# A change to a kernel

A Trainium2 kernel in Tile for eight cores. Each change is traced through the code before it is run; then its result is given, and at the end why.

## The inputs

From the reference program:

~~~python
D_MODEL = 1024
BATCH = 1
SEQ = 2048
DEPTH = 1
MIX_WIDTH = D_MODEL
SB_WIDTH = D_MODEL // 2
SB_HEADS = 8
SB_HEAD_DIM = SB_WIDTH // SB_HEADS
POOL_WIDTH = MIX_WIDTH - SB_WIDTH
POOL_WINDOWS = (2, 4, 8, 16)
POOL_GROUPS = len(POOL_WINDOWS)
POOL_GROUP_DIM = POOL_WIDTH // POOL_GROUPS
IN_WIDTH = 3 * SB_WIDTH + POOL_WIDTH
D_FF = -(-8 * D_MODEL // (3 * 256)) * 256
Q_BLOCK = 128
N_MOD = 6
EPS = 1e-6
kernel_name = "hybrid_stickbreak_pool_block"
_drawn_inputs = setup_float32
def setup_float32(seed: int = 0) -> dict:
    key = jax.random.key(0)
    ks = jax.random.split(key, 16)
    f32 = jnp.float32
    def nrm(k, shape, fan_in):
        return jax.random.normal(k, shape, f32) * fan_in ** -0.5
    def gain(k):
        return 1.0 + 0.05 * jax.random.normal(k, (DEPTH, D_MODEL), f32)
    return {
        "x": jax.random.normal(ks[0], (BATCH, SEQ, D_MODEL), f32),
        "c": jax.random.normal(ks[1], (BATCH, D_MODEL), f32),
        "w_cond": nrm(ks[2], (DEPTH, D_MODEL, N_MOD * D_MODEL), D_MODEL),
        "b_cond": 0.01 * jax.random.normal(ks[3], (DEPTH, N_MOD * D_MODEL), f32),
        "g_mix_pre": gain(ks[4]),
        "g_mix_post": gain(ks[5]),
        "w_in": nrm(ks[6], (DEPTH, D_MODEL, IN_WIDTH), D_MODEL),
        "w_pool": nrm(ks[7], (DEPTH, POOL_GROUPS, POOL_GROUP_DIM, POOL_GROUP_DIM), POOL_GROUP_DIM),
        "pool_scale": 1.0 + 0.1 * jax.random.normal(ks[8], (DEPTH, POOL_WIDTH), f32),
        "w_out": nrm(ks[9], (DEPTH, MIX_WIDTH, D_MODEL), MIX_WIDTH),
        "g_ffn_pre": gain(ks[10]),
        "g_ffn_post": gain(ks[11]),
        "w_gate": nrm(ks[12], (DEPTH, D_MODEL, D_FF), D_MODEL),
        "w_up": nrm(ks[13], (DEPTH, D_MODEL, D_FF), D_MODEL),
        "w_down": nrm(ks[14], (DEPTH, D_FF, D_MODEL), D_FF),
    }
def setup_float32(seed=0):
    import zlib
    import numpy as np
    out = dict(_drawn_inputs(seed))
    spreads = {}
    factors = {'b_cond': 3.724}
    for name, (base, spread) in spreads.items():
        noise = np.random.default_rng([zlib.crc32(name.encode()), seed]).standard_normal(out[name].shape)
        drawn = base * np.exp(spread * noise) if base else spread * noise
        out[name] = __import__('jax').numpy.asarray(drawn.astype(out[name].dtype))
    for name, factor in factors.items():
        out[name] = (out[name] * factor).astype(out[name].dtype)
    return out
def setup_inputs():
    return {k: jnp.asarray(v).astype(jnp.bfloat16) for k, v in setup_float32(0).items()}
~~~

## The kernel

This version passes the check below.

~~~python
import numpy as np
import ml_dtypes
from concourse import mybir
import concourse.bass as bass
from concourse.masks import make_identity
from concourse.libnrt import PhysicalAddress, get_dma_mask_from_physical, logical_to_physical_core_id
A = mybir.AluOpType
F = mybir.ActivationFunctionType
AX = mybir.AxisListType
BF = mybir.dt.bfloat16
F32 = mybir.dt.float32
EPS = 1e-6
WINS = (2, 4, 8, 16)
NFF = 22
NKT = 8
def input_shard_spec():
    eight = ("core_a", "core_b", "hbm")
    return {"w_cond": (None, eight, None), "c": (None, eight)}
def _bands():
    main = np.zeros((8, 2, 128, 4, 128), np.float32)
    halo = np.zeros((8, 3, 128, 4, 128), np.float32)
    j = np.arange(128)
    for r in range(8):
        for c in range(2):
            t = c * 1024 + r * 128 + j
            for g, win in enumerate(WINS):
                cnt = np.minimum(t + 1, win).astype(np.float32)
                for i in range(128):
                    main[r, c, i, g] = np.where((i <= j) & (i > j - win), 1.0 / cnt, 0.0) - (i == j)
                for p in range(16):
                    row = np.where(p - 16 > j - win, 1.0 / cnt, 0.0)
                    if r > 0:
                        halo[r, c, (r - 1) * 16 + p, g] = row
                    elif c == 1:
                        halo[r, 2, 7 * 16 + p, g] = row
    t = np.concatenate([main, halo], axis=1).transpose(0, 2, 1, 3, 4).reshape(1024, 5 * 512)
    return np.ascontiguousarray(t.astype(ml_dtypes.bfloat16))
def kernel(tc, ins, outs):
    with tc.manual_schedule(engines={mybir.EngineType.PE, mybir.EngineType.Activation, mybir.EngineType.DVE, mybir.EngineType.Pool, mybir.EngineType.SP}):
        _body(tc, ins, outs)
def _body(tc, ins, outs):
    nc = tc.nc
    G = [list(range(8))]
    out = outs[0]
    x = ins["x"]
    w_in = ins["w_in"]
    bands_d = nc.inline_tensor(_bands(), name="bands")
    A2A = dict(rearrange="R p S f -> S p R f")
    AG = dict(repeat="R p f -> S p R f")
    HAL = dict(repeat="R p f -> S (R p) f")
    def coll(dsts, srcs, pats):
        with tc.collective(replica_groups=G, shared_outs=dsts, sems=1) as cc:
            yield
            n = 0
            for d, src, pat in zip(dsts, srcs, pats):
                n += cc.remote_dma_broadcast_einops(d, src, remote_sem=cc.sems[0], **pat)
            cc.wait_inc(cc.sems[0], n, acquire=dsts)
        yield
    with tc.sbuf_pool(name="sb", bufs=1) as sb, tc.psum_pool(name="ps", bufs=1) as ps:
        def pd():
            return ps.tile([128, 512], F32, name="d", bufs=2)
        def pg():
            return ps.tile([128, 512], F32, name="g", bufs=2)
        def pz():
            return ps.tile([128, 512], F32, name="z", bufs=2)
        def pt():
            return ps.tile([128, 512], BF, name="t", bufs=1)
        def pat():
            return ps.tile([128, 512], BF, name="avb", tag="av", bufs=1)
        def pa():
            return ps.tile([128, 512], F32, name="av", tag="av", bufs=1)
        regA = sb.tile([128, 22528], BF, name="regA")
        win_t = regA[:, 0:16384].rearrange("p (k f) -> p k f", k=8)
        wc_t = regA[:, 16384:22528]
        wup = regA[:].rearrange("p (k f) -> p k f", k=8)
        wgate_t = sb.tile([128, 22528], BF, name="wgate")
        wgate = wgate_t[:].rearrange("p (k f) -> p k f", k=8)
        wout = sb.tile([128, 8, 1024], BF, name="wout")
        wpool = sb.tile([128, 4, 128], BF, name="wpool")
        xs = sb.tile([128, 2, 1024], BF, name="xs")
        band = sb.tile([128, 5, 4, 128], BF, name="band", tag="bx", bufs=1)
        ident = sb.tile([128, 128], BF, name="ident")
        onesb = sb.tile([128, 128], BF, name="onesb")
        onesf = sb.tile([128, 1], F32, name="onesf")
        nhalf = sb.tile([128, 1], F32, name="nhalf")
        maskb = sb.tile([128, 128], BF, name="maskb")
        ccol = sb.tile([128, 1], BF, name="ccol")
        vrow = sb.tile([128, 128], BF, name="vrow")
        vcol = sb.tile([128, 128], F32, name="vcol")
        rcvs = sb.tile([128, 3072], BF, name="rcvs")
        rcv = [rcvs[:, c * 1536:(c + 1) * 1536].rearrange("p (r f) -> p r f", r=8) for c in range(2)]
        kk = sb.tile([128, 2048], BF, name="kk")
        us = [sb.tile([128, 512], BF, name=f"us{c}") for c in range(2)]
        hal = [sb.tile([128, 512], BF, name=f"hal{c}") for c in range(2)]
        jk = sb.tile([128, 512], BF, name="jk")
        mods = sb.tile([128, 48], F32, name="mods")
        acol = sb.tile([128, 2, 8], F32, name="acol")
        sc = sb.tile([128, 1], BF, name="sc")
        sg0 = sb.tile([128, 1], F32, name="sg0")
        nc.vector.memset(nhalf[:], -0.5)
        nc.scalar.activation(sg0[:], nhalf[:], F.Sigmoid)
        nc.vector.memset(onesb[:], 1.0)
        nc.vector.memset(onesf[:], 1.0)
        nc.vector.memset(vrow[:], 0.0)
        nc.vector.memset(us[0][:], 0.0)
        make_identity(nc, ident[:])
        wrm = pd()
        def warm(n):
            for _ in range(n):
                nc.tensor.matmul(wrm[:], lhsT=onesb[:], rhs=us[0][:], start=True, stop=True)
        warm(10)
        nc.sync.dma_start(out=ccol[:], in_=ins["c"][0, :].rearrange("(p o) -> p o", o=1))
        nc.sync.dma_start(out=wc_t[:, 0:1024], in_=ins["w_cond"][0, :, 0:1024])
        nc.sync.dma_start(out=wc_t[:, 1024:2048], in_=ins["w_cond"][0, :, 1024:2048])
        pid = nc.sync.partition_id()
        nc.sync.dma_start(out=xs[:, 0], in_=x[0, bass.ds(pid * 128, 128), :])
        nc.scalar.dma_start(out=vrow[0:48, :], in_=ins["b_cond"][0, :].rearrange("(r f) -> r f", f=128))
        for i, n in enumerate(("g_mix_pre", "g_mix_post", "g_ffn_pre", "g_ffn_post")):
            nc.scalar.dma_start(out=vrow[48 + 8 * i:56 + 8 * i, :], in_=ins[n][0, :].rearrange("(r f) -> r f", f=128))
        nc.scalar.dma_start(out=vrow[80:84, :], in_=ins["pool_scale"][0, :].rearrange("(r f) -> r f", f=128))
        def load_win(k):
            nc.sync.dma_start(out=win_t[:, k, 0:1536], in_=w_in[0, k * 128:(k + 1) * 128, 0:1536])
        load_win(0)
        def ms_tile():
            return sb.tile([128, 1], F32, name="ms", bufs=4)
        def rstd_a(ms):
            t = sb.tile([128, 1], F32, name="rt", bufs=2)
            if len(ms) == 1:
                nc.vector.tensor_scalar(t[:], ms[0], EPS, None, A.add)
            else:
                nc.vector.tensor_scalar(t[:], ms[0], ms[1], EPS, A.add, A.add)
            return t
        def rstd_b(t):
            r = sb.tile([128, 1], F32, name="rr", bufs=2)
            nc.gpsimd.tensor_tensor(r[:], t[:], nhalf[:], A.pow)
            return r
        def transp8(src_bf, alt=False):
            tps = [pt(), ps.tile([128, 512], BF, name="db", tag="d", bufs=2) if alt else pat()]
            for k in range(8):
                nc.tensor.transpose(tps[k // 4][:, (k % 4) * 128:(k % 4 + 1) * 128], src_bf[:, k * 128:(k + 1) * 128], ident[:])
            return tps
        def evac_mod(tps, a, sh):
            hT = sb.tile([128, 8, 128], BF, name="hT", bufs=2)
            for k in range(4):
                nc.scalar.activation(hT[:, k], tps[0][:, k * 128:(k + 1) * 128], F.Identity, bias=sh[:, k:k + 1], scale=a[:, k:k + 1])
                j = k + 4
                nc.vector.tensor_scalar(hT[:, j], tps[1][:, k * 128:(k + 1) * 128], a[:, j:j + 1], sh[:, j:j + 1], A.mult, A.add)
            return hT
        nc.scalar.activation(sg0[:], ccol[:], F.Sigmoid)
        nc.vector.tensor_tensor(sc[:], ccol[:], sg0[:], A.mult)
        def mod_mm(lo, hi, tile):
            for j in range(lo, hi):
                nc.tensor.matmul(tile[:, j - lo:j - lo + 1], lhsT=wc_t[:, j * 128:(j + 1) * 128], rhs=sc[:], start=True, stop=True)
        def mod_fin(lo, hi, mg):
            nc.vector.tensor_reduce(mods[:, lo:hi], mg[:].rearrange("p r f -> p f r"), AX.X, A.add)
            nc.vector.tensor_tensor(mods[:, lo:hi], mods[:, lo:hi], vcol[:, lo:hi], A.add)
        pm = pa()
        mod_mm(0, 16, pm)
        warm(4)
        msa = sb.tile([128, 16], F32, name="msa")
        mga = sb.tile([128, 8, 16], F32, name="mga")
        nc.vector.tensor_copy(msa[:], pm[:, 0:16])
        nc.vector.tensor_copy(win_t[:, 1, 0:1], msa[:, 0:1])
        load_win(1)
        nc.sync.dma_start(out=xs[:, 1], in_=x[0, bass.ds(pid * 128 + 1024, 128), :])
        for k in range(2, 8):
            load_win(k)
        def load_u(k):
            nc.sync.dma_start(out=win_t[:, k, 1536:2048], in_=w_in[0, k * 128:(k + 1) * 128, 1536:2048])
        for k in range(4):
            load_u(k)
        xns = []
        def x_chain(c):
            ms = [ms_tile(), ms_tile()]
            for h in range(2):
                nc.scalar.activation(jk[:], xs[:, c, h * 512:(h + 1) * 512], F.Square, scale=1.0 / 32, accum_out=ms[h][:])
            r = rstd_b(rstd_a([ms[0][:], ms[1][:]]))
            xn = sb.tile([128, 1024], BF, name="xn", bufs=1)
            nc.vector.tensor_scalar(xn[:], xs[:, c], r[:], None, A.mult)
            xns.append(xn)
        g0 = coll([mga[:]], [msa[:]], [AG])
        next(g0)
        next(g0)
        x_chain(0)
        for _ in g0:
            pass
        e1src = [[None], [None]]
        e1 = [coll([rcv[c][:]], e1src[c], [A2A]) for c in range(2)]
        next(e1[0])
        vtb = ps.tile([128, 512], BF, name="vtb", tag="g", bufs=2)
        nc.tensor.transpose(vtb[:, 0:128], vrow[:], ident[:])
        nc.vector.tensor_copy(vcol[:], vtb[:, 0:128])
        tp0 = transp8(xns[0])
        warm(3)
        mod_fin(0, 16, mga)
        nc.vector.scalar_tensor_tensor(acol[:, 0], mods[:, 8:16], 1.0, vcol[:, 48:56], A.add, A.mult)
        hT0 = evac_mod(tp0, acol[:, 0], mods[:, 0:8])
        x_chain(1)
        nc.gpsimd.memset(maskb[:], 0.0)
        nc.gpsimd.affine_select(maskb[:], maskb[:], [[-1, 128]], A.is_gt, -1e30, base=0, channel_multiplier=1)
        nc.gpsimd.memset(kk[64:128, :], 0.0)
        NM = 3
        mbuf = [sb.tile([128, 513], F32, name=f"m{i}") for i in range(NM)]
        pbuf = [sb.tile([128, 513], F32, name=f"P{i}") for i in range(4)]
        for i in range(NM):
            nc.vector.memset(mbuf[i][:, 512:513], 1.0)
        def proj_units(c, hT, mk):
            qp, kp = mk(), mk()
            vp = pg()
            for k in range(8):
                for h in range(8):
                    t = (qp, kp)[h // 4]
                    nc.tensor.matmul(t[:, (h % 4) * 128:(h % 4 + 1) * 128], lhsT=win_t[:, k, h * 128:(h + 1) * 128],
                                     rhs=hT[:, k], start=(k == 0 and h % 4 == 0), stop=(k == 7), skip_group_check=True)
                nc.tensor.matmul(vp[:], lhsT=hT[:, k], rhs=win_t[:, k, 1024:1536], start=(k == 0), stop=(k == 7))
                yield
            snd = sb.tile([128, 2048], BF, name="snd", tag="scr", bufs=1)[:, 0:1536].rearrange("p (h f) -> p h f", h=8)
            sv = snd.rearrange("p (a b) f -> p b a f", b=2)
            for b in range(2):
                nc.scalar.copy(sv[0:64, b, :, 0:128], qp[64 * b:64 * b + 64, :].rearrange("p (a t) -> p a t", a=4))
                nc.vector.tensor_copy(sv[64:128, b, :, 0:128], kp[64 * b:64 * b + 64, :].rearrange("p (a t) -> p a t", a=4))
            nc.scalar.copy(snd[:, :, 128:192], vp[:].rearrange("p (h f) -> p h f", h=8))
            if c == 0:
                nc.vector.memset(wc_t[:, 2048:2049], 0.0)
            e1src[c][0] = snd
            if c == 1:
                yield
            for _ in e1[c]:
                pass
            yield
        def copy_k(c):
            nc.vector.tensor_copy(kk[0:64, c * 1024:(c + 1) * 1024].rearrange("p (r t) -> p r t", r=8), rcv[c][64:128, :, 0:128])
        def u_units(c, hT):
            up = pg()
            for k in range(8):
                nc.tensor.matmul(up[:], lhsT=hT[:, k], rhs=win_t[:, k, 1536:2048], start=(k == 0), stop=(k == 7))
                if k % 2 == 1:
                    yield
            nc.scalar.copy(us[c][:], up[:])
            yield
        gg = []
        msb = sb.tile([128, 32], F32, name="msb")
        mgb = sb.tile([128, 8, 32], F32, name="mgb")
        xb = coll([mgb[:], hal[0][:]], [msb[:], us[0][112:128, :]], [AG, HAL])
        yb = coll([hal[1][:]], [us[1][112:128, :]], [HAL])
        def mods_b1():
            pm = pg()
            mod_mm(16, 48, pm)
            yield
            nc.scalar.copy(msb[:], pm[:, 0:32])
            yield
        def mods_b2():
            mod_fin(16, 48, mgb)
            nc.vector.scalar_tensor_tensor(acol[:, 1], mods[:, 32:40], 1.0, vcol[:, 64:72], A.add, A.mult)
            gcs = []
            for i, (mo, go) in enumerate(((16, 56), (40, 72))):
                gc = sb.tile([128, 8], BF, name=f"gc{i}")
                nc.vector.tensor_tensor(gc[:], mods[:, mo:mo + 8], vcol[:, go:go + 8], A.mult)
                gcs.append(gc)
            yield
            for i in range(2):
                if i == 1:
                    yield "gg0"
                g = sb.tile([128, 1024], BF, name=f"gg{i}")
                for h in range(2):
                    gp = pd()
                    for j in range(4):
                        k = h * 4 + j
                        nc.tensor.matmul(gp[:, j * 128:(j + 1) * 128], lhsT=gcs[i][:, k:k + 1].to_broadcast([128, 128]), rhs=ident[:], start=True, stop=True, skip_group_check=True)
                    nc.scalar.copy(g[:, h * 512:(h + 1) * 512], gp[:])
                gg.append(g)
                yield
        pieces = []
        for tb in range(16):
            L = (tb + 1) * 128
            top = (L - 1) // 512
            for j in range(top, -1, -1):
                lo, hi = j * 512, min(j * 512 + 512, L)
                pieces.append(dict(tb=tb, lo=lo, n=hi - lo, diag=hi == L, first=j == top, last=j == 0))
        NC0 = sum(p["tb"] < 8 for p in pieces)
        NP = len(pieces)
        avt = {}
        def att_z(q):
            p = pieces[q]
            tb, lo, n = p["tb"], p["lo"], p["n"]
            z = pd() if q < 4 else pz()
            nc.tensor.matmul(z[:, 0:n], lhsT=rcv[tb // 8][:, tb % 8, 0:128], rhs=kk[:, lo:lo + n], start=True, stop=not p["diag"], skip_group_check=True)
            if p["diag"]:
                nc.tensor.matmul(z[:, n - 128:n], lhsT=ident[:], rhs=maskb[:], start=False, stop=True, skip_group_check=True)
            nc.scalar.activation(mbuf[q % NM][:, 512 - n:512], z[:, 0:n], F.Sigmoid, scale=-0.125)
        def att_scan(q):
            p = pieces[q]
            n = p["n"]
            m = mbuf[q % NM]
            P = pbuf[q % 4]
            o = 512 - n
            nc.vector.tensor_tensor_scan(P[:, o:513][:, ::-1], m[:, o:513][:, ::-1], onesf[:].to_broadcast([128, n + 1]),
                                         1.0 if p["first"] else pieces[q - 1]["carry"], A.mult, A.mult)
            p["carry"] = P[:, o:o + 1]
        def att_sub(q):
            p = pieces[q]
            n = p["n"]
            P = pbuf[q % 4]
            o = 512 - n
            p["w"] = w = sb.tile([128, 512], BF, name="w", bufs=5)
            eng = nc.gpsimd
            eng.tensor_tensor(w[:, 0:n], P[:, o + 1:513], P[:, o:512], A.subtract)
        def att_T(q):
            p = pieces[q]
            n = p["n"]
            tp = pt()
            for b in range(n // 128):
                nc.tensor.transpose(tp[:, b * 128:(b + 1) * 128], p["w"][:, b * 128:(b + 1) * 128], ident[:])
            p["wT"] = wT = sb.tile([128, 512], BF, name="wT", bufs=3)
            nc.scalar.copy(wT[:, 0:n], tp[:, 0:n])
        def att_av(q):
            p = pieces[q]
            tb, lo, n = p["tb"], p["lo"], p["n"]
            c, i = tb // 8, tb % 8
            if c not in avt:
                avt[c] = pa()
            for b in range(n // 128):
                sblk = lo // 128 + b
                nc.tensor.matmul(avt[c][:, i * 64:(i + 1) * 64], lhsT=p["wT"][:, b * 128:(b + 1) * 128],
                                 rhs=rcv[sblk // 8][:, sblk % 8, 128:192],
                                 start=(p["first"] and b == 0), stop=(p["last"] and b == n // 128 - 1), skip_group_check=True)
        LT, LA = 4, 5
        snd2s = {}
        rcv2s = [sb.tile([128, 8, 64], BF, name=f"rcv2{c}") for c in range(2)]
        e2src = [[None], [None]]
        e2 = [coll([rcv2s[c][:]], e2src[c], [A2A]) for c in range(2)]
        def att_done(c):
            snd2s[c] = sb.tile([128, 8, 64], BF, name="snd2", bufs=1)
            nc.scalar.copy(snd2s[c][:].rearrange("p i f -> p (i f)"), avt[c][:])
            e2src[c][0] = snd2s[c][:]
            for _ in e2[c]:
                pass
        def att_steps():
            for s in range(NP + LA):
                if s < NP:
                    att_z(s)
                if 0 <= s - 1 < NP:
                    att_scan(s - 1)
                if 0 <= s - 2 < NP:
                    att_sub(s - 2)
                yield s, 0
                if 0 <= s - LA < NP:
                    att_av(s - LA)
                    if s - LA == NC0 - 1:
                        att_done(0)
                    if s - LA == NP - 1:
                        att_done(1)
                if 0 <= s - LT < NP:
                    att_T(s - LT)
                yield s, 1
        def pool_units(c, mixT):
            pp = pg()
            for g in range(4):
                gs = slice(g * 128, (g + 1) * 128)
                nc.tensor.matmul(pp[:, gs], lhsT=us[c][:, gs], rhs=band[:, c, g], start=True, stop=False, skip_group_check=True)
                if c == 0:
                    nc.tensor.matmul(pp[:, gs], lhsT=hal[0][:, gs], rhs=band[:, 2, g], start=False, stop=True, skip_group_check=True)
                else:
                    nc.tensor.matmul(pp[:, gs], lhsT=hal[1][:, gs], rhs=band[:, 3, g], start=False, stop=False, skip_group_check=True)
                    nc.tensor.matmul(pp[:, gs], lhsT=hal[0][:, gs], rhs=band[:, 4, g], start=False, stop=True, skip_group_check=True)
            pl = sb.tile([128, 512], BF, name="pl", bufs=1)
            nc.scalar.copy(pl[:], pp[:])
            yield
            py = pg()
            for g in range(4):
                gs = slice(g * 128, (g + 1) * 128)
                nc.tensor.matmul(py[:, gs], lhsT=wpool[:, g], rhs=pl[:, gs], start=True, stop=True, skip_group_check=True)
            for g in range(4):
                gs = slice(g * 128, (g + 1) * 128)
                nc.scalar.activation(mixT[:, 4 + g], py[:, gs], F.Copy, scale=vcol[:, 80 + g:81 + g])
            yield
        res = {}
        mixTs = [sb.tile([128, 8, 128], BF, name=f"mixT{c}") for c in range(2)]
        def mixer_units(c):
            mixT = mixTs[c]
            mx = [pd(), pd()] if c == 0 else [pz(), pz()]
            def mm(ks):
                for k in ks:
                    for h in range(2):
                        nc.tensor.matmul(mx[h][:], lhsT=mixT[:, k], rhs=wout[:, k, h * 512:(h + 1) * 512],
                                         start=(k == 4), stop=(k == 3))
            mm((4, 5))
            yield
            mm((6, 7))
            yield
            rcv2 = rcv2s[c]
            tp = pt()
            for k in range(4):
                nc.tensor.transpose(tp[:, k * 128:(k + 1) * 128], rcv2[:, 2 * k:2 * k + 2, :].rearrange("p a f -> p (a f)"), ident[:])
            nc.scalar.copy(mixT[:, 0:4].rearrange("p k t -> p (k t)"), tp[:, 0:512])
            yield
            mm((0, 1))
            mm((2, 3))
            x1 = sb.tile([128, 1024], F32, name="x10") if c == 0 else sb.tile([128, 1280], F32, name="x11", tag="bx", bufs=1)[:, 0:1024]
            ms = [ms_tile(), ms_tile()]
            for h in range(2):
                hs = slice(h * 512, (h + 1) * 512)
                nc.scalar.activation(jk[:], mx[h][:], F.Square, scale=1.0 / 32, accum_out=ms[h][:])
            yield
            nc.vector.tensor_tensor(x1[:, 0:512], mx[0][:], gg[0][:, 0:512], A.mult)
            yield
            r = rstd_b(rstd_a([ms[0][:], ms[1][:]]))
            nc.vector.tensor_tensor(x1[:, 512:1024], mx[1][:], gg[0][:, 512:1024], A.mult)
            yield
            ms2 = [ms_tile(), ms_tile()]
            for h in range(2):
                hs = slice(h * 512, (h + 1) * 512)
                nc.vector.scalar_tensor_tensor(x1[:, hs], x1[:, hs], r[:], xs[:, c, hs], A.mult, A.add)
                nc.scalar.activation(jk[:], x1[:, hs], F.Square, scale=1.0 / 32, accum_out=ms2[h][:])
                yield
            yield
            r2 = rstd_b(rstd_a([ms2[0][:], ms2[1][:]]))
            yield
            xn = sb.tile([128, 1024], BF, name="xn", bufs=1)
            for h in range(2):
                hs = slice(h * 512, (h + 1) * 512)
                nc.scalar.activation(xn[:, hs], x1[:, hs], F.Copy, scale=r2[:])
            yield
            res[c] = (x1, xn)
            yield
        def ffn_units(c):
            x1, xn = res[c]
            h2T = evac_mod(transp8(xn, alt=(c == 0)), acol[:, 1], mods[:, 24:32])
            if c == 1:
                nc.scalar.activation(sg0[:], nhalf[:], F.Silu)
            yield
            if c == 0:
                hff = sb.tile([128, NFF, 128], BF, name="hff")
            else:
                hff = rcvs[:, 0:NFF * 128].rearrange("p (f t) -> p f t", f=NFF)
            for j in range(NFF // 2):
                gu = pg()
                for k in range(8):
                    for q in range(4):
                        W = wgate if q < 2 else wup
                        f = (2 * j + q % 2) * 128
                        nc.tensor.matmul(gu[:, q * 128:(q + 1) * 128], lhsT=W[:, k, f:f + 128], rhs=h2T[:, k],
                                         start=(k == 0 and q == 0), stop=(k == 7), skip_group_check=True)
                    if k % 2 == 1 and k < 7:
                        yield
                sg = sb.tile([128, 256], F32, name="sg", bufs=2)
                if c == 0:
                    nc.scalar.activation(sg[:], gu[:, 0:256], F.Sigmoid)
                    nc.vector.tensor_tensor(sg[:], sg[:], gu[:, 0:256], A.mult)
                else:
                    nc.scalar.activation(sg[:], gu[:, 0:256], F.Silu)
                nc.vector.tensor_tensor(hff[:, 2 * j:2 * j + 2].rearrange("p a t -> p (a t)"), sg[:], gu[:, 256:512], A.mult)
                yield
            gu_done[0] = 1
            dn = [pd(), pd()]
            for f in range(NFF):
                wd = wd_tiles.pop(0)
                for h in range(2):
                    nc.tensor.matmul(dn[h][:], lhsT=hff[:, f], rhs=wd[:, h * 512:(h + 1) * 512],
                                     start=(f == 0), stop=(f == NFF - 1))
                yield
            scr = sb.tile([128, 1024], F32, name="scr", tag="scr", bufs=1)
            ms = [ms_tile(), ms_tile()]
            for h in range(2):
                g = 1 - h
                nc.scalar.activation(jk[:], dn[g][:], F.Square, scale=1.0 / 32, accum_out=ms[g][:])
                nc.vector.tensor_tensor(scr[:, h * 512:(h + 1) * 512], dn[h][:], gg[1][:, h * 512:(h + 1) * 512], A.mult)
            r = rstd_b(rstd_a([ms[0][:], ms[1][:]]))
            yield
            for q in range(4):
                qs = slice(q * 256, (q + 1) * 256)
                nc.vector.scalar_tensor_tensor(xs[:, c, qs], scr[:, qs], r[:], x1[:, qs], A.mult, A.add)
            yield
        gat0 = tc.dram_tile([1024, 1024], BF, name="gat0")
        def gather(c):
            np_ = 1 if c == 0 else 4
            if c == 0:
                dsts = [gat0[:]]
                dst = lambda i, r: gat0[r * 128:(r + 1) * 128, :]
            else:
                ga = wgate_t[:, 0:8192].rearrange("p (i r f) -> p i r f", i=4, r=8)
                dsts = [ga[:, i] for i in range(4)]
                dst = lambda i, r: ga[:, i, r]
            w = 1024 // np_
            with tc.collective(replica_groups=G, shared_outs=dsts, sems=np_ + 1) as cc:
                yield
                if c == 0:
                    passed = cc.remote_sem_update_broadcast(cc.sems[1]).ins
                for arm in tc.SwitchCoreId([mybir.EngineType.Pool], n=128):
                    rank = arm.logical % 8
                    base = arm.logical - rank
                    phys = [logical_to_physical_core_id(base + r, arm.node_id_4, trn_type="TRN2") for r in range(8)]
                    masks = [get_dma_mask_from_physical(p, phys[0]) for p in phys]
                    to = PhysicalAddress.from_phys(phys[0], node_id=arm.node_id_4)
                    for i in range(np_):
                        cc.remote_dma(dst(i, rank), xs[:, c, i * w:(i + 1) * w], remote_sem=cc.sems[i], pid=to.pnc, routing_id=to.rid, dma_engine_mask=masks[rank])
                    if rank == 0:
                        for i in range(np_):
                            cc.wait_inc(cc.sems[i], sum(m.bit_count() for m in masks), acquire=[dsts[i]])
                if c == 0:
                    cc.wait_inc(cc.sems[1], passed.remote_sem_inc(), acquire=dsts)
            if c == 0:
                with tc.If(pid == 0):
                    for h in range(4):
                        nc.sync.dma_start(out=out[0, h * 256:(h + 1) * 256, :], in_=gat0[h * 256:(h + 1) * 256, :])
            else:
                for i in range(4):
                    eng = nc.scalar if i % 2 else nc.sync
                    eng.dma_start(out=out[0, 1024:2048, i * w:(i + 1) * w].rearrange("(r p) f -> p r f", p=128), in_=ga[:, i])
            yield
        def take(g, n=1):
            v = None
            for _ in range(n):
                try:
                    v = next(g)
                except StopIteration:
                    return "end"
            return v
        def drain(g):
            while take(g) != "end":
                pass
        p0 = proj_units(0, hT0, pd)
        take(p0, 2)
        hT1 = evac_mod(transp8(xns[1]), acol[:, 0], mods[:, 0:8])
        p1 = proj_units(1, hT1, pz)
        take(p0, 3)
        take(p1)
        take(p0, 2)
        take(p1)
        take(p0)
        take(p0)
        next(e1[1])
        take(p1, 4)
        for lo in range(2048, 6144, 352):
            hi = min(lo + 352, 6144)
            nc.sync.dma_start(out=wc_t[:, lo:hi], in_=ins["w_cond"][0, :, lo:hi])
        for k in range(4, 8):
            load_u(k)
        for q in range(5):
            nc.sync.dma_start(out=band[:, q].rearrange("p g f -> p (g f)"), in_=bands_d[bass.ds(pid * 128, 128), q * 512:(q + 1) * 512])
        nc.sync.dma_start(out=wpool[:], in_=ins["w_pool"][0].rearrange("g k d -> k g d"))
        for k in range(8):
            for lo, hi in ((0, 352), (352, 704), (704, 1024)):
                nc.sync.dma_start(out=wout[:, k, lo:hi], in_=ins["w_out"][0, k * 128:(k + 1) * 128, lo:hi])
        drain(p0)
        copy_k(0)
        wd_tiles = []
        gu_done = [0]
        def ffn_loads(W, nm):
            for lo in range(0, 2816, 352):
                    kn = 1 if nm == "w_gate" and lo < 2112 else 2
                    for k in range(0, 8, kn):
                        nc.sync.dma_start(out=W[:, k:k + kn, lo:lo + 352],
                                          in_=ins[nm][0, k * 128:(k + kn) * 128, lo:lo + 352].rearrange("(k p) f -> p k f", p=128))
        def down_loads(c, fs=range(NFF)):
            for f in fs:
                if c == 1 and f < 8:
                    wd = wout[:, f]
                else:
                    wdt = sb.tile([128, 1024], BF, name="wd", bufs=9)
                    wd = wdt[:]
                nc.sync.dma_start(out=wd, in_=ins["w_down"][0, f * 128:(f + 1) * 128, :])
                wd_tiles.append(wd)
        u0, u1 = u_units(0, hT0), u_units(1, hT1)
        b1 = mods_b1()
        m0 = mixer_units(0)
        mb = mods_b2()
        f0 = None
        plan = {
            0: lambda: take(p1),
            1: lambda: take(p1),
            2: lambda: (take(p1), take(u0, 2)),
            3: lambda: take(u0, 2),
            4: lambda: (drain(p1), take(b1)),
            5: lambda: (drain(u0), take(b1)),
            7: lambda: next(xb),
            9: lambda: (drain(xb), ffn_loads(wgate, "w_gate")),
            10: lambda: copy_k(1),
            12: lambda: take(mb),
            13: lambda: next(e2[0]),
            14: lambda: drain(pool_units(0, mixTs[0])),
            15: lambda: [None for _ in iter(lambda: take(mb), "gg0")],
            17: lambda: take(u1, 2),
            18: lambda: (drain(u1), ffn_loads(wup, "w_up"), down_loads(0)),
            21: lambda: next(yb),
            22: lambda: drain(yb),
            34: lambda: drain(mb),
            36: lambda: drain(pool_units(1, mixTs[1])),
            NP - 2: lambda: next(e2[1]),
        }
        for s, half in att_steps():
            if half == 1 and s in plan:
                plan[s]()
            if s >= 19 - (1 - half) and f0 is None:
                if take(m0) == "end":
                    f0 = ffn_units(0)
            if f0 is not None:
                take(f0)
        m1 = mixer_units(1)
        for n in (2, 3, 2, 1):
            take(m1)
            take(f0, n)
        while take(m1) != "end":
            take(f0, 1)
        down_loads(1, range(8))
        while gu_done[0] == 0:
            take(f0)
        f1 = ffn_units(1)
        while True:
            take(f1)
            if take(f0) == "end":
                break
        g0 = gather(0)
        take(g0)
        take(f1, 3)
        drain(g0)
        down_loads(1, range(8, NFF))
        gu_done[0] = 0
        take(f1, 2)
        g1 = gather(1)
        while gu_done[0] == 0:
            take(f1)
        take(f1, 3)
        take(g1)
        drain(f1)
        drain(g1)
~~~

## The check

Each version is built for the chip and then run in the instruction-level simulator with its race detector on. The run must end, and the outputs must be finite and agree with the reference within bounds. A version can fail by a data race, a semaphore race, a deadlock, NaN or inf, wrong values, a read of memory that it has not written, or a refusal by the build. The simulator fills memory that was never written with NaN and refuses most reads of bytes that still belong to an earlier tile. Tile gives a tile its slot at its first write; tiles of one tag take their slots in the order in which the code first writes them, while other ready work may be reordered; a deadlock over slots is found when the kernel is built.

## Change 1, to the kernel above

~~~diff
--- before.py
+++ after.py
@@ -167,7 +167,7 @@
             load_win(k)
         def load_u(k):
             nc.sync.dma_start(out=win_t[:, k, 1536:2048], in_=w_in[0, k * 128:(k + 1) * 128, 1536:2048])
-        for k in range(4):
+        for k in range(8):
             load_u(k)
         xns = []
         def x_chain(c):
@@ -263,7 +263,7 @@
                     yield "gg0"
                 g = sb.tile([128, 1024], BF, name=f"gg{i}")
                 for h in range(2):
-                    gp = pd()
+                    gp = pg()
                     for j in range(4):
                         k = h * 4 + j
                         nc.tensor.matmul(gp[:, j * 128:(j + 1) * 128], lhsT=gcs[i][:, k:k + 1].to_broadcast([128, 128]), rhs=ident[:], start=True, stop=True, skip_group_check=True)
@@ -534,8 +534,6 @@
         for lo in range(2048, 6144, 352):
             hi = min(lo + 352, 6144)
             nc.sync.dma_start(out=wc_t[:, lo:hi], in_=ins["w_cond"][0, :, lo:hi])
-        for k in range(4, 8):
-            load_u(k)
         for q in range(5):
             nc.sync.dma_start(out=band[:, q].rearrange("p g f -> p (g f)"), in_=bands_d[bass.ds(pid * 128, 128), q * 512:(q + 1) * 512])
         nc.sync.dma_start(out=wpool[:], in_=ins["w_pool"][0].rearrange("g k d -> k g d"))
@@ -578,10 +576,10 @@
             10: lambda: copy_k(1),
             12: lambda: take(mb),
             13: lambda: next(e2[0]),
-            14: lambda: drain(pool_units(0, mixTs[0])),
-            15: lambda: [None for _ in iter(lambda: take(mb), "gg0")],
-            17: lambda: take(u1, 2),
-            18: lambda: (drain(u1), ffn_loads(wup, "w_up"), down_loads(0)),
+            14: lambda: take(u1, 2),
+            15: lambda: (drain(u1), ffn_loads(wup, "w_up"), down_loads(0)),
+            17: lambda: drain(pool_units(0, mixTs[0])),
+            18: lambda: [None for _ in iter(lambda: take(mb), "gg0")],
             21: lambda: next(yb),
             22: lambda: drain(yb),
             34: lambda: drain(mb),
~~~

### Trace

1. The diff, hunk by hunk.
   - Hunk 1: `for k in range(8): load_u(k)` issues all eight DMAs into `win_t[:, k, 1536:2048]` early on the SP queue.
   - Hunk 2: in `mods_b2`, `gp` moves from tag "d" to tag "g". Both are F32 [128, 512] with bufs=2. This serves gg0 and gg1.
   - Hunk 3: the late `load_u` for k=4..7 goes.
   - Hunk 4: plan entries are permuted. Step 14 is now `take(u1, 2)`, step 15 is `drain(u1)` with the `w_up` and `w_down` loads, step 17 is `pool_units(0)`, and step 18 is gg0.

2. Hunks 1 and 3: does an early write of `win_t` land on bytes in use? `win_t` is `regA[:, 0:16384]`, viewed as 8 rows of 2048. `load_u(7)` writes elements 15872..16383. `wc_t` starts at 16384, so the modulation weights are untouched. `load_win(k)` writes columns 0..1535 of each row, and the one-element copy `win_t[:, 1, 0:1]` is column 0. The regions are disjoint. The set k=0..7 is loaded exactly once, and the first reader is `u_units(0)` at step 2. The removed block held four DMAs and no explicit wait. Closed.

3. Hunk 4, weights: does `ffn_loads(wup)` at step 15 overwrite `regA` while it is still needed? `wup` is all 22528 elements of `regA`. Its readers are `mod_mm(0, 16, pm)` (before the loop), the projections (p1 drained at step 4), `mod_mm(16, 48, pm)` (first `take(b1)`, step 4), `u0` (drained at step 5) and `u1`. The entry reads `(drain(u1), ffn_loads(wup, ...), ...)`, so the last reads are coded before the first write, and Tile's dependency tracking makes the DMAs wait on them. Nothing from step 16 on reads `win_t` or `wc_t`: `pool_units` reads `us`, `hal`, `band`, `wpool` and `vcol`, and gg0 reads `gcs` and `ident`.

4. `u1` earlier: `take(u1, 2)` allocates one `up` and runs k=0..3. `drain(u1)` runs k=4..7 and copies to `us[1]`. It needs `hT1`, evacuated before the loop, and `win_t[:, k, 1536:2048]` for all eight k. `us[1]` is first exported by `next(yb)` at 21 and its drain at 22, both later. `up` is the only "g" tile written between 14 and 15, so there is no competition for its two slots.

5. SP blocking: `down_loads(0)` asks for 22 "wd" tiles with bufs=9, so SP stalls at the tenth until f0's down matmuls read earlier ones. That stall may now begin before `att_done(0)`. With tb 0..3 giving one piece each and 4..7 two each, NC0=12, so `att_done(0)` comes at s = 12-1+5 = 16. Would the e2[0] exchange be stuck behind SP? If these exchanges sat on SP, the old code would already hang. `yb` at 22 comes after `down_loads(0)` at 18, and `pool_units(1)` at 36 reads `hal[1]` on the in-order PE. f0's down matmuls come only after the loop (NP = 12+12+16 = 40; see step 8). The exchanges therefore cannot depend on the stalled SP queue, and the later sends are unaffected by when SP stalls. No cycle there.

6. Open collective window: `next(e2[0])` at 13 opens it and `att_done(0)` closes it at 16. It now spans the `u1` matmuls, an ACT copy and SP loads; before, it spanned the pool work and gg0. The buffers shared are `rcv2s[0]` and the source `snd2`, and none of the moved work touches either. The order of the collectives (xb, e2[0], yb, e2[1]) is unchanged on every core.

7. Does `mixer_units(0)` meet its inputs? The test `s >= 19 - (1 - half)` first holds at (18, 0), ahead of plan[18], which runs at (18, 1). Take 1 of m0 allocates both "d" tiles and multiplies `mixT[:, 4]` and `[:, 5]`. Those were written by `pool_units(0)` at (17, 1), which is earlier. `hal[0]` for the pool came from `drain(xb)` at 9. Takes 2 to 5 fall at (19,0), (19,1), (20,0) and (20,1). Take 3 reads `rcv2s[0]`, done at 16. Take 5 reads `gg[0]`, appended at (18,1). So the Python list is filled and the bytes are written in time.

   With gg0 after m0's opening, two `pd()` tiles would have collided with `mx`, which is held until `gg[0]` is read. In tag "g" at (18,1), pool's `pp` and `py` have all their readers coded and b1's `pm` was copied at 5. Both gp tiles can get slots, each freed by its `nc.scalar.copy`.

8. gg1 at step 34 is the remaining place: can gp starve against an open `gu`? m0 yields 12 times, so take 12 is at (24,0). At (24,1) it ends and f0 makes take 1. By (34,0) f0 has made 20 takes: one for the transposes, and 19 = 4·4+3. So j=4 has stopped after k=5 with its `gu` accumulating in one "g" slot.

   `drain(mb)` then writes gp twice before `gu` can finish on PE. gp for h=0 takes the other slot once j=3's `gu` has been read by ACT and DVE, whose instructions are already queued. gp for h=1 must reuse that same slot after the ACT copy. Would strict rotation instead hand it the open `gu` slot and hang? The description of Tile says slots come from a free pool.

   The old code has the same shape at 36: 24 takes, 23 = 4·5+3, j=5's `gu` open, and `pp` then `py` written from "g". Rotation would have deadlocked that passing build. The free slot is therefore what the second gp gets. By step 36 both gp tiles are released again.

9. PSUM banks and flags: the pool is still d2+g2+z2+t1+av1 = 8 banks. A gp sits in a different bank from the open `gu`, so its `start=True` clears no bits of the running sum; the Trainium skill's PSUM page says `first_mm` clears only the 2 KiB bank it writes. Each gp column block is single-shot, so clearing between the four loses nothing. ACT reads gp only after the tracked PE writes, and the matmul operands and dtypes are unchanged.

10. Weighing: no moved read precedes its writer, no dependency is dropped, and values are the same arithmetic. The riskiest new access is gg1's second `gp = pg()` at step 34 with `gu` half accumulated. It closes through `nc.scalar.copy(g[:, h * 512:(h + 1) * 512], gp[:])`, which frees the other slot without needing later PE work. The forecast is a pass, with a slot deadlock as the residual risk.

Verdict before the run: it passes the check (chance of passing: 86 in 100).

### Result

The version passed the check.

## Why change 1 passed

A near version deadlocked:

~~~text
concourse.bass_interp.DeadlockException: Deadlock detected!
Tile d_999 (needed by I-1000, InstMatmult from kernel.py::269) is waiting for a slot of tag 'd' (without tag= or offset=, a tile's tag is its name) of pool 'ps' (bufs=2); all of that tag's slots are held by d_981, d_982.
Tile wd_895 (needed by I-896, InstDMACopy from kernel.py::560) is waiting for a slot of tag 'wd' (without tag= or offset=, a tile's tag is its name) of pool 'sb' (bufs=9); all of that tag's slots are held by wd_877, wd_879, wd_881, wd_883, wd_885, wd_887, wd_889, wd_891, wd_893.
If the tiles on a line above must be live at the same time, raise bufs= for their tag or give some of them another tag.
[cut]
~~~

From that version to this one:

~~~diff
--- before.py
+++ after.py
@@ -264,5 +264,5 @@
                 g = sb.tile([128, 1024], BF, name=f"gg{i}")
                 for h in range(2):
-                    gp = pd()
+                    gp = pg()
                     for j in range(4):
                         k = h * 4 + j
~~~

In the original plan gg0 was built at step 15, before `mixer_units(0)` opened at half (18, 0). Change 1 moves it to plan step 18, half 1, which is after `mx = [pd(), pd()]` has been written.

Those two tiles hold both slots of tag "d" until `nc.vector.tensor_tensor(x1[:, 0:512], mx[0][:], gg[0][:, 0:512], A.mult)` and its partner have read them. Both reads need `gg[0]`. With `gp = pd()`, `gg[0]` in turn needs a "d" slot, so the wait closes on itself. The near version's message shows this: d_999, the tile written by the `gp` matmul, waits while d_981 and d_982 hold the tag. Those two were numbered back to back, after the wd tiles of plan step 15 and before d_999, and there `mx = [pd(), pd()]` is the only pair of "d" tiles in the code. The wd line lists SP stalled at its tenth weight tile; the down matmuls that would free a slot come later on PE than the blocked `gp` matmul, so it is a consequence.

The line `gp = pg()` breaks the cycle. At step 18 the earlier "g" tiles (`vtb`, `vp`, `pm`, `up`, `pp`, `py`) all have readers that need nothing from gg0, so `gp` gets slots and each `nc.scalar.copy` frees one. At step 34 gg1 meets one open `gu`; the other slot serves both `gp` tiles in turn.

The early loads of `win_t[:, k, 1536:2048]` touch disjoint columns, and `wup` overwrites `regA` only after `drain(u1)`.

On a chip. No chip run of this version is shown, and a pass in the simulator leaves that open.

The trace in hindsight. The forecast was right. Step 7 decided it: it named the collision of two `pd()` tiles with `mx`, which the near run confirms. Step 8's doubt about `gp` beside an open `gu` is settled by the pass; its free-slot reading rested partly on an inference from the old build.

Step 5's "f0's down matmuls come only after the loop" recounts as true: from take 1 at (24,1), `f0` is taken every half to (44,1), 41 takes in all, and 1+44 takes precede the first down matmul.

To carry over. When work that allocates from a two-slot PSUM tag is moved past the point where another unit opens both slots, check whether those slots' release reads what the moved work produces; if so it needs a slot that frees independently (another tag, or a higher `bufs=` where the banks allow it), or it has to stay before that point.
